# A change to a kernel

A Trainium2 kernel in raw Bass. Each change is traced through the code before it is run; then its result is given, and at the end why.

## The inputs

From the reference program:

~~~python
D_MODEL = 1024
BATCH = 1
SEQ = 512
DEPTH = 1
DEC_BATCH = 8
DEC_SEQ = 1
PAST_LEN = 2048
PAGE_SIZE = 128
SSD_EXPAND = 2
D_SSD = SSD_EXPAND * D_MODEL
SSD_HEAD_DIM = 64
SSD_HEADS = D_SSD // SSD_HEAD_DIM
SSD_GROUPS = 4
SSD_STATE = 128
CONV_WIDTH = 4
SSD_CHUNK = 128
D_XBC = D_SSD + 2 * SSD_GROUPS * SSD_STATE
ATT_HEAD_DIM = 64
ATT_SLOTS = 8
ATT_GROUPS = ((128, 1), (512, 4), (2048, 16))
N_ATT_GROUPS = 3
ATT_HEADS = ATT_SLOTS * N_ATT_GROUPS
D_ATT_QK = ATT_HEADS * ATT_HEAD_DIM
D_ATT = ATT_SLOTS * ATT_HEAD_DIM
ATT_SCALE = ATT_HEAD_DIM ** -0.5
ROPE_THETA = 10000.0
EPS = 1e-6
N_IN = D_SSD + D_XBC + SSD_HEADS + 3 * D_ATT_QK + D_ATT + 2 * D_MODEL
kernel_name = 'ssd_dilated_swa_gated_hybrid_step'
F32 = jnp.float32
_drawn_inputs = setup_inputs
def setup_inputs(seed: int = 0) -> dict:
    key = jax.random.key(seed)
    ks = jax.random.split(key, 24)
    nrm = jax.random.normal
    win_rows = [min(w, PAST_LEN) for (w, _) in ATT_GROUPS]
    dt0 = jnp.exp(jax.random.uniform(ks[0], (DEPTH, SSD_HEADS)) * (np.log(0.1) - np.log(0.001)) + np.log(0.001))
    return {
        'x_prompt': nrm(ks[1], (BATCH, SEQ, D_MODEL), F32),
        'x_sample': nrm(ks[2], (DEC_BATCH, DEC_SEQ, D_MODEL), F32),
        'state_conv': nrm(ks[3], (DEPTH, DEC_BATCH, CONV_WIDTH - 1, D_XBC), F32),
        'state_ssm': 0.1 * nrm(ks[4], (DEPTH, DEC_BATCH, SSD_HEADS, SSD_HEAD_DIM, SSD_STATE), F32),
        'cache_kv_w128': nrm(ks[5], (DEPTH, DEC_BATCH, win_rows[0], 2, ATT_SLOTS, ATT_HEAD_DIM), F32),
        'cache_kv_w512': nrm(ks[6], (DEPTH, DEC_BATCH, win_rows[1], 2, ATT_SLOTS, ATT_HEAD_DIM), F32),
        'cache_kv_w2048': nrm(ks[7], (DEPTH, DEC_BATCH, win_rows[2], 2, ATT_SLOTS, ATT_HEAD_DIM), F32),
        'norm_w': 1.0 + 0.02 * nrm(ks[8], (DEPTH, D_MODEL), F32),
        'w_in': nrm(ks[9], (DEPTH, D_MODEL, N_IN), F32) * D_MODEL ** -0.5,
        'conv_w': nrm(ks[10], (DEPTH, CONV_WIDTH, D_XBC), F32) * CONV_WIDTH ** -0.5,
        'conv_b': 0.01 * nrm(ks[11], (DEPTH, D_XBC), F32),
        'dt_bias': dt0 + jnp.log(-jnp.expm1(-dt0)),
        'a_log': jnp.log(jax.random.uniform(ks[12], (DEPTH, SSD_HEADS), F32, 1.0, 16.0)),
        'd_skip': 1.0 + 0.1 * nrm(ks[13], (DEPTH, SSD_HEADS), F32),
        'ssd_norm_w': 1.0 + 0.02 * nrm(ks[14], (DEPTH, D_SSD), F32),
        'q_norm_w': 1.0 + 0.02 * nrm(ks[15], (DEPTH, ATT_HEAD_DIM), F32),
        'k_norm_w': 1.0 + 0.02 * nrm(ks[16], (DEPTH, ATT_HEAD_DIM), F32),
        'w_ssd_br': nrm(ks[17], (DEPTH, D_SSD, D_MODEL), F32) * D_SSD ** -0.5,
        'w_att_br': nrm(ks[18], (DEPTH, D_ATT, D_MODEL), F32) * D_ATT ** -0.5,
        'w_out': nrm(ks[19], (DEPTH, D_MODEL, D_MODEL), F32) * D_MODEL ** -0.5,
    }
def setup_inputs(seed=0):
    import zlib
    import numpy as np
    out = dict(_drawn_inputs(seed))
    spreads = {}
    factors = {'conv_b': 3.33, 'ssd_norm_w': 5.87, 'q_norm_w': 8.0, 'k_norm_w': 3.327}
    for name, (base, spread) in spreads.items():
        noise = np.random.default_rng([zlib.crc32(name.encode()), seed]).standard_normal(out[name].shape)
        drawn = base * np.exp(spread * noise) if base else spread * noise
        out[name] = __import__('jax').numpy.asarray(drawn.astype(out[name].dtype))
    for name, factor in factors.items():
        out[name] = (out[name] * factor).astype(out[name].dtype)
    return out
~~~

## The kernel

This version passes the check below. Parts that the changes do not touch are left out, as marked.

~~~python
from contextlib import ExitStack
import numpy as np
import concourse.bass as bass
from concourse import mybir
F32 = mybir.dt.float32
F32R = mybir.dt.float32r
ALU = mybir.AluOpType
ACT = mybir.ActivationFunctionType
AX = mybir.AxisListType
P = 128
D = 1024
T = 512
B = 8
R = B + T
HALF = R // 2
KD = D // P
SLOT = 2048
NT = T // P
DSSD, GROUPS, NSTATE, HEADS = 2048, 4, 128, 32
DXBC = DSSD + 2 * GROUPS * NSTATE
UNITS = DSSD // P
PER_GROUP = UNITS // GROUPS
SLOTS, HD, NG = 8, 64, 3
DATT = SLOTS * HD
HP = SLOTS // 2
WINDOWS = (128, 512, 2048)
DILATIONS = (1, 4, 16)
EPS = 1e-6
EXP_LN = 6
SCALE = HD ** -0.5
TAPS = 4
XU = DXBC // P
S0 = TAPS - 1 + T
BUF = S0 + TAPS * B
CONV = BUF - (TAPS - 1)
CS = T + TAPS - 1
TAIL = (TAPS - 1) * (1 + B)
RING = 7
NKEYS = P
HALVES = 2 * NG
HC = DATT // 2
HH = SLOTS // 2
_SIZES = [DSSD, DXBC, HEADS, NG * DATT, NG * DATT, NG * DATT, DATT, D, D]
OFF = dict(zip(["z", "xbc", "dt", "q", "k", "v", "za", "gs", "ga"], np.cumsum([0] + _SIZES[:-1]).tolist()))
OFF_X, OFF_B, OFF_C = OFF["xbc"], OFF["xbc"] + DSSD, OFF["xbc"] + DSSD + GROUPS * NSTATE
def weight_items():
    items = [(s, x) for x in range(HALVES) for s in "qkv"]
    items += [("za", 0), ("za", 1), ("dt", 0)]
    for g in range(GROUPS):
        items.append(("bc", g))
        for j in range(2 * g, 2 * g + 2):
            items += [("x", j), ("z", j)]
    items += [("gs", j) for j in range(4)]
    for j in range(2):
        items += [("ga", 2 * j), ("ga", 2 * j + 1), ("ba", j)]
    items += [("bs", j) for j in range(KD)]
    items += [("wo", j) for j in range(4)]
    return items
ITEMS = weight_items()
ITEM_AT = {it: i for i, it in enumerate(ITEMS)}
POOL_SPLITS = ()
SPREAD_FIRST = 3
DT_AT = 5
HALF_DONE = (NG - 1) * B + B // 2 - 1
SLOT_ROWS = 2 * (NT + 1) + 4
SLOTS_S = 5
PHASE_ENDS = (5, 10, 13)
SHAPES = {"dt": (KD, P), "bs": (UNITS, P), "ba": (4, 512)}
def item_units(i):
    return tuple(range({"q": 0, "k": 0, "v": 0, "dt": 1, "bs": 1, "ba": 4}.get(ITEMS[i][0], 2)))
def plan():
    out = [("squares",), ("split", 0), ("init",)]
    def proj(*item, unit=None):
        i = ITEM_AT[item]
        if i + 1 < len(ITEMS) and not unit and ("split", i + 1) not in out:
            out.append(("split", i + 1))
        units = item_units(i) if unit is None else (unit,)
        out.append(("proj", i, units))
        return ("use", i, units)
    za_uses = []
    def whole(*item):
        out.append(proj(*item))
    def side_steps():
        at = {}
        for n in range(NG * SLOTS):
            x, m = divmod(n, HH)
            pair, e = divmod(m, 2)
            first = SLOT_ROWS * HALVES - 2 + 3 * pair if x == HALVES - 1 else SLOT_ROWS * (x + 1) + SLOT_ROWS // 2 * pair
            prev = 1 if n < SLOTS else 0
            steps = [("scores", 0)] + [("prev", 1)] * prev + [("exps", 1 + prev + e), ("probs", 2 + prev + e), ("values", 4 + prev)]
            for op, d in steps:
                at.setdefault(first + d, []).append((op, n))
        return at
    at = side_steps()
# ... lines 95 to 99 left out
        def step(op, ago):
            if 0 <= j - ago < len(rows):
                i, t = rows[j - ago]
                if ITEMS[i][0] != "v" and (op != "turn" or t < NT):
                    out.append((op, i, t))
# ... lines 105 to 124 left out
    for unit in range(2):
# ... lines 126 to 129 left out
    for d in range(late):
        out += za_steps[len(za_steps) * d // late:len(za_steps) * (d + 1) // late]
        slot(j + d)
    def tiles(item, unit):
        i = ITEM_AT[item]
        return [("proj", i, (unit,), k) for k in range(KD)], ("use", i, (unit,))
    n = B * NG
    out += [("barrier",)] + za_uses
    use = proj("za", 1, unit=0)
    out += [use, ("turnq",), ("merge",)]
    dt_tiles, _ = tiles(("dt", 0), 0)
    za_tiles, za_use = tiles(("za", 1), 1)
    bc_tiles, use = tiles(("bc", 0), 0)
    fill = dt_tiles + za_tiles
    for p in range(n // 2 + 1):
        if p < n // 2:
            out += [("key", 2 * p), ("key", 2 * p + 1)] + fill[2 * p:2 * p + 2]
        if 2 * p + 2 == len(fill):
            out += [za_use, ("split", ITEM_AT["bc", 0])]
        if p == 1:
            out.append(("mergeexps",))
        if p > 0:
            out.append(("score", p - 1))
        if DT_AT <= p < DT_AT + 3:
            out.append(("dt", p - DT_AT))
    out.append(("samplemax",))
    for i in range(SPREAD_FIRST):
        out.append(("spread", i))
    out += bc_tiles[:KD - 2] + [("sampleprobs", 0), ("sampleprobs", 1), ("selfprobs",), ("dt", 3), ("split", ITEM_AT["x", 0])]
    late = NG * HP - SPREAD_FIRST
    for i in range(n):
        out.append(("value", i))
        if i == 1:
            out.append(("ownvalues",))
        if i * late // n > (i - 1) * late // n:
            out.append(("spread", SPREAD_FIRST + i * late // n))
        if i == HALF_DONE + 1:
            out.append(("valuesum", 0))
    out += bc_tiles[KD - 2:] + [("valuesum", 1), ("gated",), ("barrier",), ("decays",)]
    for g in range(GROUPS):
        u = PER_GROUP * g
        if g > 0:
            use = proj("bc", g, unit=0)
            out += [("ssdS", u - 1), ("ssdE", u)]
        out.append(use)
        use = proj("bc", g, unit=1)
        out += [("ssdY", u - 1), ("ssdZ", u - 1)] if g > 0 else [("dtrows",)]
        out.append(use)
        use = proj("x", 2 * g, unit=0)
        out += [("bc", g), use]
        if g > 0:
            out.append(("gsquare", g - 1))
        use = proj("x", 2 * g, unit=1)
        if g > 0:
            out += [("ssdA", u)]
        else:
            out += [("ssdE", 0), ("ssdA", 0)]
        out.append(use)
        for kind, j in (("z", 2 * g), ("x", 2 * g + 1), ("z", 2 * g + 1)):
            use = proj(kind, j, unit=0)
            if g > 0 and u == PER_GROUP * g:
                _, i, units = out.pop()
                steps = [("proj", i, units, k) for k in range(KD)]
                out += steps[:KD // 2] + [("gnorm", g - 1)] + steps[KD // 2:]
            out += [("ssdS", u), ("ssdE", u + 1), use]
            use = proj(kind, j, unit=1)
            out += [("ssdY", u), ("ssdA", u + 1), ("ssdZ", u), use]
            u += 1
    use = proj("gs", 0, unit=0)
    out += [("ssdS", UNITS - 1), use]
    use = proj("gs", 0, unit=1)
    out += [("ssdY", UNITS - 1), ("ssdZ", UNITS - 1), use, ("gsquare", GROUPS - 1)]
    use = proj("gs", 1, unit=0)
    out += [use, ("gnorm", GROUPS - 1)]
    use = proj("gs", 1, unit=1)
    out += [use, ("barrier",), ("oparts",)]
    use = proj("gs", 2, unit=0)
# ... lines 207 to 211 left out
    for beat, (kind, j, unit) in enumerate(rest):
        use = proj(kind, j, unit=unit)
# ... lines 214 to 239 left out
PLAN = plan()
# ... lines 241 to 253 left out
ROW_RING = row_ring()
PW_NORM, PW_CONV = 0, KD
PW_CONVB = PW_CONV + XU * TAPS
PW_SNORM = PW_CONVB + XU
PW_D = PW_SNORM + UNITS
PW_DTB, PW_ALOG = PW_D + UNITS, PW_D + UNITS + 1
PW_QW = PW_ALOG + 1
PW_KW = PW_QW + HD
NPARAM = PW_KW + HD
C_ID, C_CAUSAL, C_PREV, C_STRIDED, C_TRI = 0, P, 2 * P, 3 * P, 4 * P
C_PLACE = 5 * P
RT = 2 * NT + 1
C_COS = C_PLACE + 2 * SLOTS * B - B
C_SIN = C_COS + RT * HD // 2
NCONST = C_SIN + RT * HD // 2
class Bank:
    def __init__(self, tile, filled, freed):
        self.tile, self.filled, self.freed = tile, filled, freed
        self.uses, self.frees = {}, 0
    def take(self, pe, key):
        assert key not in self.uses, key
        if self.frees:
            pe.wait_ge(self.freed, self.frees)
        self.uses[key] = len(self.uses) + 1
        self.frees += 1
    def full(self, eng, key):
        eng.wait_ge(self.filled, self.uses[key])
class Chain:
    def __init__(self, eng, sem):
        self.eng, self.sem, self.n = eng, sem, 0
    def link(self, ins):
        self.n += 1
        ins.then_inc(self.sem, 1)
        self.eng.wait_ge(self.sem, self.n)
class Arena:
    def __init__(self, nc, base, end):
        self.nc, self.at, self.end = nc, base, end
    def tile(self, name, shape, dt=F32):
        t = self.nc.alloc_sbuf_tensor_at(name, shape, dt, offset=self.at)
        self.at += (int(np.prod(shape[1:])) * 4 + 31) // 32 * 32
        assert self.at <= self.end, (name, self.at, self.end)
        return t
def hybrid_kernel(nc, xT, wpack, params, consts, sel_in, state_conv, ssm_in, caches,
                  y_out, tail_out, ssmp_out, kvp_out, ssms_out, kvs_out):
    ctx = ExitStack()
    with ctx:
        def sem(name):
            return ctx.enter_context(nc.semaphore(name))
        def sb(name, shape, dt=F32):
            return ctx.enter_context(nc.sbuf_tensor(name, shape, dt))
# ... lines 304 to 309 left out
        par = sb("par", [P, NPARAM])
# ... lines 311 to 320 left out
        a0 = Arena(nc, base, end)
        qS = a0.tile("qS", [B, 3, NG, T])
        oU = a0.tile("oU", [P, NG, HP, T])
        mst = a0.tile("mst", [P, NG, NT, SLOTS])
        lst = a0.tile("lst", [P, NG, NT, SLOTS])
        a1 = Arena(nc, a0.at, end)
        Sx = a1.tile("Sx", [P, 2, 2 * NT - 1, P])
        PT = a1.tile("PT", [P, 2, 2 * NT - 1, P])
        qT = a1.tile("qT", [P, 2, 2, T])
        kT = a1.tile("kT", [P, 2, 2, T])
        st = a1.tile("st", [P, NT, HC])
        vv = a1.tile("vv", [P, 2, NT, HC])
        ropeA = a1.tile("ropeA", [P, 2, RT, HD])
        ropeB = a1.tile("ropeB", [P, 2, RT, HD])
        vT = a1.tile("vT", [P, 2, T + B])
        sq = a1.tile("sq", [P, 2, HC])
        ss = a1.tile("ss", [P, 2, HH])
        rst = a1.tile("rst", [P, 2, HH])
        qn = a1.tile("qn", [P, 2, HC])
        t1 = a1.tile("t1", [P, 2, HC])
        t2 = a1.tile("t2", [P, 2, HC])
        l2 = a1.tile("l2", [P, 2, NT - 1])
        mx2 = a1.tile("mx2", [P, 2, NT - 1])
        nm = a1.tile("nm", [P, 2, NT])
        ai = Arena(nc, a0.at, end)
        xw = ai.tile("xw", [P, KD, R])
        xsq = ai.tile("xsq", [P, KD, R])
        rs = ai.tile("rs", [P, R])
        a2 = Arena(nc, a0.at, end)
        selR = a2.tile("selR", [SLOTS, HP, P], F32R)
        mH_ = a2.tile("mH_", [SLOTS, NG, T], F32R)
        mT = a2.tile("mT", [SLOTS, NG, T])
        lT = a2.tile("lT", [SLOTS, NG, T])
        mL_ = nc.alloc_sbuf_tensor_at("mL_", [SLOTS, NG, T], F32R, offset=a2.at - 4 * NG * T)
        merge_end_ = a2.at
        mm_ = a2.tile("mm_", [SLOTS, T])
        den = a2.tile("den", [SLOTS, T])
        dtmp = a2.tile("dtmp", [SLOTS, T])
        ring = a2.tile("ring", [P, RING, T])
        sel = nc.alloc_sbuf_tensor_at("sel", [SLOTS, HP, P], F32, offset=a2.at)
        acT = a2.tile("acT", [HEADS, R])
        decT = a2.tile("decT", [HEADS, R])
        dtT = a2.tile("dtT", [HEADS, R])
        dsS = a2.tile("dsS", [HEADS, 2 * B])
        VD = nc.alloc_sbuf_tensor_at("VD", [P, 2, T], F32, offset=a2.at)
        mtmp = nc.alloc_sbuf_tensor_at("mtmp", [P, T], F32, offset=a2.at + 8 * T)
        KT = a2.tile("KT", [P, 4, HP, NKEYS + 1])
        selfK = a2.tile("selfK", [P, NG * HP * B])
        zero = a2.tile("zero", [P, P])
        headm = a2.tile("headm", [P, SLOTS])
        rowm = a2.tile("rowm", [P, 2 * B])
        Ms = a2.tile("Ms", [P, 2])
        nMs = a2.tile("nMs", [P, 2])
        ls = a2.tile("ls", [P, 2])
        lr = a2.tile("lr", [P, 2])
        gta = a2.tile("gta", [P, R])
        zg = a2.tile("zg", [P, HP, R])
        score_end_ = a2.at
        qz = a2.tile("qz", [P, NG, B, HP * SLOTS])
        at = Arena(nc, merge_end_ - 8 * NG * T, merge_end_ - 4 * NG * T)
        onesm = at.tile("onesm", [HEADS, R])
        Acol = at.tile("Acol", [HEADS, 1])
        pS = at.tile("pS", [P, 2, NG * (NKEYS + 1)])
        ab = Arena(nc, merge_end_, merge_end_ + 4 * NG * T)
        dt0 = ab.tile("dt0", [HEADS, R])
        dt1 = ab.tile("dt1", [HEADS, R])
        pTs = ab.tile("pTs", [P, 2, NG, 4, SLOTS])
        SD = ab.tile("SD", [B, NG, SLOTS, B])
        pself = ab.tile("pself", [P, 2, NG, SLOTS])
        a3 = Arena(nc, base, end)
        ygn = a3.tile("ygn", [P, UNITS, R])
        ceil_ = a3.at
        XS = a3.tile("XS", [P, UNITS, B])
        ZS = a3.tile("ZS", [P, UNITS, B])
        BCS = a3.tile("BCS", [P, 2, GROUPS, B])
        dsb = a3.tile("dsb", [P, UNITS, 2 * B])
        gS = a3.tile("gS", [P, KD, R])
        Eb = nc.alloc_sbuf_tensor_at("Eb", [P, 2, 2, T], F32, offset=a3.at - 4 * 6 * R)
        kept_ = a3.at
        tail = a3.tile("tail", [P, XU, TAIL])
        buf = a3.tile("buf", [P, 2, BUF])
        cacc = a3.tile("cacc", [P, CONV])
        cth = a3.tile("cth", [P, CONV])
        wcv = a3.tile("wcv", [P, XU, TAPS + 1])
        BT = a3.tile("BT", [P, CONV])
        CT = a3.tile("CT", [P, CONV])
        xu = a3.tile("xu", [P, 3, CONV])
        Brm = a3.tile("Brm", [P, NT, P])
        CBm = a3.tile("CBm", [P, NT, P])
        zs = a3.tile("zs", [P, 2, R])
        ztn = a3.tile("ztn", [P, R])
        xdt = a3.tile("xdt", [P, NT, P])
        xdec = a3.tile("xdec", [P, NT, P])
        Lb = a3.tile("Lb", [P, 2, NT, P])
        dcol = a3.tile("dcol", [P, HEADS, NT])
        hst = a3.tile("hst", [P, 2, NT, P])
        dtrm = a3.tile("dtrm", [P, NT, 3, HEADS])
        nac = a3.tile("nac", [P, NT, HEADS])
        yb = a3.tile("yb", [P, T])
        sq2 = [nc.alloc_sbuf_tensor_at(f"sq2{i}", [P, T], F32, offset=kept_ - 4 * R * (2 - i)) for i in range(2)]
        sq2 += [a3.tile(f"sq2{i}", [P, T]) for i in range(2, PER_GROUP)]
        ac2 = a3.tile("ac2", [4 * HEADS, T], F32R)
        id2 = a3.tile("id2", [4 * HEADS, HEADS], F32R)
        stc = nc.alloc_sbuf_tensor_at("stc", [P, XU, B, TAPS - 1], F32, offset=max(a3.at, score_end_))
        ad = Arena(nc, base, ceil_)
        oddE = ad.tile("oddE", [HEADS, 2, HD])
        odd = ad.tile("odd", [HEADS, 2])
        own_pair = ad.tile("own_pair", [HEADS, UNITS])
        dsM = ad.tile("dsM", [HEADS, UNITS, 2 * B])
        dends = ad.tile("dends", [HEADS, HEADS, NT])
        grs = con[:, C_COS:C_COS + T]
        a4 = Arena(nc, kept_, end)
        oH = a4.tile("oH", [P, HP, R], F32R)
        oL = a4.tile("oL", [P, HP, R], F32R)
        mix = a4.tile("mix", [P, KD, R])
        late_ = a4.at
        Bsp = a4.tile("Bsp", [P, B, P])
        outer = a4.tile("outer", [P, B, P])
        sc = a4.tile("sc", [P, B, P])
        slots = [nc.alloc_sbuf_tensor_at(f"slot{i}", [P, B, P], F32, offset=oT_at + 4096 * i) for i in range(2)]
        slots += [a4.tile(f"slot{i}", [P, B, P]) for i in range(2, SLOTS_S)]
        XD = a4.tile("XD", [P, UNITS, B])
        cbp = a4.tile("cbp", [P, GROUPS, B])
        cbd = a4.tile("cbd", [P, GROUPS, B])
        y8 = a4.tile("y8", [P, UNITS, B])
        yt = a4.tile("yt", [P, UNITS, B])
        rs8 = a4.tile("rs8", [P, GROUPS, B])
# ... lines 448 to 453 left out
        banks = [Bank(ctx.enter_context(nc.psum_tensor(f"bank{i}", [P, 512], F32)),
# ... lines 455 to 477 left out
        S = {n: sem("s_" + n) for n in names}
        ends = {}
        def cm_units():
            out, c = {}, 0
            for i, it in enumerate(ITEMS):
                for s in item_units(i):
                    out[i, s] = c
                    c += 1
            return out
        CMU = cm_units()
        def cm_bank(i, s, hf):
            if ITEMS[i] == ("za", 0):
                return banks[((0, 1), (2, 6))[s][hf]]
            if (ITEMS[i], s) == (("za", 1), 0):
                return banks[3 + hf]
            return banks[2 * (CMU[i, s] % 2) + hf]
        def wslot(w, i):
            k, n = SHAPES.get(ITEMS[i][0], (KD, 2 * P))
            return w[:, i % 2, 0:k * n].rearrange("p (k n) -> p k n", k=k)
        def qk_count(i, t):
            return (2 * (i // 3) + i % 3) * (NT + 1) + t
        def kept_tiles(x):
            return (NT - 1,) if x < 2 else range(NT)
        def k_stores(t, x):
            return 16 * sum(t in kept_tiles(y) for y in range(x + 1))
        def v_stores(x):
            return 16 * sum(len(kept_tiles(y)) + 1 for y in range(x % 2, x + 1, 2))
        CV = {}
        for i, it in enumerate(ITEMS):
            for s in range(2):
                if it[0] == "bc":
                    CV[i, s] = (len(CV), UNITS + s * GROUPS + it[1])
                elif it[0] == "x":
                    CV[i, s] = (len(CV), 2 * it[1] + s)
        CV_BC = [CV[ITEM_AT["bc", g], 1][0] + 1 for g in range(GROUPS)]
        CV_X = [CV[ITEM_AT["x", u // 2], u % 2][0] + 1 for u in range(UNITS)]
        def pv_done(eng, n):
            banks[7].full(eng, ("O", n // 2))
        def row_bank(i, t):
            return banks[ROW_RING["row", i, t]]
        def col_bank(i, unit, hf):
            return banks[ROW_RING["col", i, unit, hf]]
        def turn_bank(i, unit):
            return banks[ROW_RING["vturn", i, unit]]
        def score_bank(n):
            return banks[3 + n % 2]
        def keys_done(n):
            return n + 1 if n < HALF_DONE else max(HALF_DONE + 1, n)
        def spread_bank(i):
            return banks[(0, 1, 4)[i % 3]]
        merge_banks = [banks[i] for i in (0, 2, 6, 1, 3, 7)]
        block = ctx.enter_context(nc.Block())
        @block.tensor
        def _(pe):
            nbar = [0]
            def barrier():
                nbar[0] += 1
                if nbar[0] < 3:
                    pe.drain().then_inc(S["phase_ended"], 1)
                    pe.wait_ge(S["phase_ended"], 5 * nbar[0])
            def row_columns(t):
                return slice(0, P) if t == NT else slice(B + P * t, B + P * (t + 1))
            def proj_cols(i, units, tile, kind, j):
                srcH, srcL = {"bs": (yH, yL), "ba": (oH, oL), "wo": (mH, mL)}.get(kind, (xH, xL))
                nk = SHAPES.get(kind, (KD,))[0]
                if kind == "ba":
                    pe.wait_ge(S["o_low_ready"], HP)
                for s in units:
                    bk = [cm_bank(i, s, hf) for hf in range(2)]
                    for hf in range(2):
                        if tile in (None, 0):
                            bk[hf].take(pe, ("cm", i, s, hf))
                    for k in range(nk) if tile is None else (tile,):
                        if kind == "bs" and j == 0:
                            pe.wait_ge(S["y_low_ready"], k + 1)
# ... lines 553 to 564 left out
            for step in PLAN:
# ... lines 566 to 698 left out
                elif op == "spread":
# ... lines 700 to 703 left out
                    pe.matmul(bk.tile[:, :], selR[:, hp, :], mH_[:, g, :], start=True, stop=False)
                    pe.matmul(bk.tile[:, :], selR[:, hp, :], mL_[:, g, :], start=False, stop=True).then_inc(bk.filled, 1)
                elif op == "key":
                    n = a[0]
# ... lines 708 to 748 left out
                elif op == "ownvalues":
                    pe.wait_ge(S["sample_probs_turned"], 3)
                    bk = banks[5]
                    bk.take(pe, ("so",))
# ... lines 753 to 757 left out
                elif op == "value":
# ... lines 759 to 763 left out
                    if n in (0, B // 2):
                        bk.take(pe, ("vs", c))
                        pe.matmul(bk.tile[:, :], zero[:, :], con[:, 0:T], start=True, stop=False, skip_group_check=True)
                        pe.wait_ge(S["sample_probs_turned"], c + 1)
                    pe.wait_ge(S[f"cache_loaded{m % RING}"], 16 * (m // RING + 1))
                    mm = pe.matmul(bk.tile[32 * r:32 * r + SLOTS, :], pTs[:, c, g, r, :], ring[:, m % RING, :],
# ... lines 770 to 889 left out
        def _(sp):
# ... lines 891 to 899 left out
            def shift(g, b, r, n):
                src = caches[g][b, r + 1:r + 1 + n].rearrange("r c -> (r c)").rearrange("(a x) -> a x", a=P)
                dst = kvs_out[g][b, r:r + n].rearrange("r c -> (r c)").rearrange("(a x) -> a x", a=P)
                sp.dma_start(dst, src).then_inc(S["cache_shifted"], 16)
            def load(i):
                it = ITEMS[i]
                if i >= 2:
                    sp.wait_ge(S["weight_low_ready"], i - 1)
                k, n = SHAPES.get(it[0], (KD, 2 * P))
                sp.dma_start(raw[:, i % 2, 0:k * n], wpack[i, :, 0:k * n]).then_inc(S[f"weights_loaded{i % 2}"], 16)
            per = -(-len(pieces) // (len(ITEMS) - 8))
            npieces = len(pieces)
            for step in PLAN:
                op, a = step[0], step[1:]
                if op == "barrier":
                    nbar += 1
                    if nbar < 3:
                        sp.drain().then_inc(S["phase_ended"], 1)
                        sp.wait_ge(S["phase_ended"], 5 * nbar)
                elif op == "init":
                    sp.dma_start(par[:, :], params).then_inc(S["tables_loaded"], 16)
                    sp.dma_start(con[:, :], consts).then_inc(S["tables_loaded"], 16)
                elif op == "split":
                    load(a[0])
                    for _ in range(0 if a[0] == 0 or ITEMS[a[0]][0] in ("za", "dt") else per):
                        if pieces:
                            shift(*pieces.pop(0))
                elif op == "merge":
                    sp.dma_start(sel[:, :, :], sel_in[0:SLOTS, 0:HP, :]).then_inc(S["selectors_loaded"], 16)
                elif op == "key" and a[0] < B * NG or op == "value":
                    g, b = divmod(a[0], B)
                    m = a[0] + (B * NG if op == "value" else 0)
                    c = T if op == "value" else 0
                    if RING <= m < B * NG + RING:
                        sp.wait_ge(S["keys_turned"], m - RING + 1)
                    elif m >= B * NG + RING:
                        sp.wait_ge(S["cached_v_used"], keys_done(m - B * NG - RING))
                    sp.dma_start(ring[:, m % RING, :], caches[g][b, 0:WINDOWS[g]:DILATIONS[g], c:c + T])\
                      .then_inc(S[f"cache_loaded{m % RING}"], 16)
                elif op == "valuesum" and a[0] == 0:
                    sp.wait_ge(S["sample_exps"], 2)
                    sp.dma_start(stc[:, :, :, :], state_conv).then_inc(S["conv_state_loaded"], 16)
                elif op == "sprep":
                    sp.wait_ge(S["o_low_ready"], HP)
                    for u in range(SLOTS_S):
                        sp.dma_start(slots[u][:, :, :], ssm_in[u]).then_inc(S[f"state_loaded{u}"], 16)
                elif op == "sload":
                    u = a[0]
                    if u >= SLOTS_S:
                        sp.wait_ge(S[f"state_kept{u % SLOTS_S}"], 16 * (u // SLOTS_S))
                        sp.dma_start(slots[u % SLOTS_S][:, :, :], ssm_in[u]).then_inc(S[f"state_loaded{u % SLOTS_S}"], 16)
                elif op == "ssdZ":
                    u = a[0]
                    sp.wait_ge(S["last_state_ready"], u + 1)
                    sp.dma_start(ssmp_out[u], hst[:, u % 2, NT - 1, :]).then_inc(S[f"state_stored{u % 2}"], 16)
# ... lines 955 to 976 left out
        def _(pool):
            nbar = 0
            outs = 0
            for step in PLAN:
                op, a = step[0], step[1:]
                if op == "barrier":
# ... lines 983 to 993 left out
                    pool.drain().then_inc(S["phase_ended"], 1)
                    pool.wait_ge(S["phase_ended"], PHASE_ENDS[nbar - 1])
                elif op == "use" and a[1][:1] == (0,) and ITEMS[a[0] + 1:][:1] and ITEMS[a[0] + 1][0] in POOL_SPLITS:
                    i = a[0] + 1
# ... lines 998 to 1058 left out
                elif op == "ssdA":
                    u = a[0]
                    pool.wait_ge(S["conv_ready"], CV_X[u])
                    nc.gpsimd.tensor_copy(XS[:, u, :], xu[:, u % 3, CS:CONV:TAPS]).then_inc(S["x_samples_kept"], 1)
                    for e in range(2):
                        n = 2 * u + e
                        pool.wait_ge(S["chunk_exps_ready"], n + 1)
                        nc.gpsimd.tensor_tensor(Eb[:, u % 2, e, :], Eb[:, u % 2, e, :], CT[:, 0:T], ALU.mult).then_inc(S["scaled_c_ready"], 1)
                elif op == "ssdZ":
                    u = a[0]
# ... lines 1069 to 1096 left out
        def _(act):
            nbar = 0
            ch = Chain(act, S["act_order"])
            A = nc.scalar.activation
            def cp(out, in_):
                return nc.scalar.copy(out, in_)
            def free(bk):
                act.sem_inc(bk.freed, 1)
            def both(i, s):
                for hf in range(2):
                    cm_bank(i, s, hf).full(act, ("cm", i, s, hf))
            def table(n):
                act.add_instruction(mybir.InstLoadActFuncSet(name=nc.get_next_instruction_name(), act_func_set_id=n, ins=[], outs=[]))
            table(EXP_LN)
            for step in PLAN:
                op, a = step[0], step[1:]
                if op == "barrier":
                    nbar += 1
                    act.drain().then_inc(S["phase_ended"], 1)
                    act.wait_ge(S["phase_ended"], PHASE_ENDS[nbar - 1])
                elif op == "squares":
                    for k in range(KD):
# ... lines 1119 to 1137 left out
                elif op == "use":
# ... lines 1139 to 1149 left out
                    elif it[0] in ("bc", "x"):
                        for s in a[1]:
# ... lines 1152 to 1154 left out
                            if n == 0:
                                act.wait_ge(S["conv_state_loaded"], 16)
                                act.wait_ge(S["conv_weights_ready"], 1)
                            else:
                                act.wait_ge(S["conv_ready"], n)
# ... lines 1160 to 1166 left out
                            cp(tail[:, cu, :].rearrange("p (b w) -> p b w", w=TAPS - 1),
                               bb[:, S0 - TAPS:BUF].rearrange("p (b w) -> p b w", w=TAPS)[:, :, 1:TAPS]).then_inc(S["conv_tail_kept"], 1)
                            A(cacc[:, :], bb[:, 0:CONV], ACT.Identity, bias=wcv[:, cu, TAPS:TAPS + 1], scale=wcv[:, cu, 0:1])\
                                .then_inc(S["conv_rows_placed"], 1)
# ... lines 1171 to 1281 left out
                elif op == "key" and a[0] < B * NG:
# ... lines 1283 to 1285 left out
                    if n >= 4:
                        act.wait_ge(S["keys_scored"], keys_done(n - 4))
                    cp(KT[:, n % 4, :, 0:NKEYS], bk.tile[:, :].rearrange("p (h k) -> p h k", h=HP)).then_inc(S["keys_turned"], 1)
                    act.wait_ge(S["keys_turned"], n + 1)
                    free(bk)
# ... lines 1291 to 1311 left out
                elif op == "dt" and a[0] == 0:
                    table(EXP_LN)
                    act.wait_ge(S["tables_loaded"], 32)
                    act.wait_ge(S["dt_operands"], 1)
                    A(Acol[:, :], par[0:HEADS, PW_ALOG:PW_ALOG + 1], ACT.Exp).then_inc(S["dt_activations"], 1)
                    A(dt1[:, :], dt1[:, :], ACT.Exp).then_inc(S["dt_activations"], 1)
                elif op == "dt" and a[0] == 1:
# ... lines 1319 to 1324 left out
                elif op == "dtrows":
                    act.wait_ge(S["ac_parts_ready"], 1)
                    cp(ac2[2 * HEADS:4 * HEADS, :], ac2[0:2 * HEADS, :].bitcast(F32)).then_inc(S["ac_parts_doubled"], 1)
                    banks[6].full(act, ("dends",))
                    A(dcol[:, :, :].rearrange("p h c -> p (h c)"), banks[6].tile[:, 0:HEADS * NT], ACT.Exp).then_inc(S["chunk_decays_kept"], 1)
                    act.wait_ge(S["chunk_decays_kept"], 1)
                    free(banks[6])
                elif op == "bc":
                    g = a[0]
                    banks[4].full(act, ("Brm", g))
                    if g > 0:
                        banks[4].full(act, ("st", 4 * g - 1))
                    cp(Brm[:, :, :], banks[4].tile[:, :].rearrange("p (c n) -> p c n", c=NT)).then_inc(S["b_rows_ready"], 1)
                    act.wait_ge(S["b_rows_ready"], g + 1)
                    free(banks[4])
# ... lines 1340 to 1415 left out
        def _(dve):
            nbar = 0
            ch = Chain(dve, S["dve_order"])
            V = nc.vector
            TT, TS, STT = V.tensor_tensor, V.tensor_scalar, V.scalar_tensor_tensor
            def free(bk):
                dve.sem_inc(bk.freed, 1)
            V.memset(mean_g[:, :], float(GROUPS) / DSSD)
            V.memset(ones[:, :], 1.0).then_inc(S["constants_set"], 1)
            V.memset(epsc[:, :], EPS).then_inc(S["constants_set"], 1)
            for step in PLAN:
                op, a = step[0], step[1:]
                if op == "barrier":
                    nbar += 1
                    dve.drain().then_inc(S["phase_ended"], 1)
                    dve.wait_ge(S["phase_ended"], PHASE_ENDS[nbar - 1])
                    if nbar == 2:
                        V.memset(buf[:, 0, 0:TAPS - 1], 0.0)
                        V.memset(buf[:, 1, 0:TAPS - 1], 0.0)
                        ch.link(TS(wcv[:, :, 0:TAPS], par[:, PW_CONV:PW_CONVB].rearrange("p (u w) -> p u w", w=TAPS), 0.5, None, ALU.mult))
                        ch.link(TS(wcv[:, :, TAPS:TAPS + 1], par[:, PW_CONVB:PW_SNORM].unsqueeze(2), 0.5, None, ALU.mult))
                        dve.sem_inc(S["conv_weights_ready"], 1)
                elif op == "squares":
                    for k in range(1, KD):
                        dve.wait_ge(S["rows_squared"], k + 1)
                        ins = TT(xsq[:, 0, :], xsq[:, 0, :], xsq[:, k, :], ALU.add)
                        if k < KD - 1:
                            ch.link(ins)
                    ins.then_inc(S["squares_added"], 1)
                elif op == "init":
                    dve.wait_ge(S["tables_loaded"], 32)
                    dve.wait_ge(S["row_scale_ready"], 1)
                    for k in range(KD + 2):
                        if k < KD:
                            STT(out=xw[:, k, :], in0=xw[:, k, :], scalar=par[:, PW_NORM + k:PW_NORM + k + 1], in1=rs[:, :],
                                op0=ALU.mult, op1=ALU.mult).then_inc(S["scaled_rows_ready"], 1)
                        if k >= 2:
                            dve.wait_ge(S["x_high_ready"], k - 1)
                            TT(xL[:, k - 2, :], xw[:, k - 2, :], xH[:, k - 2, :].bitcast(F32), ALU.subtract).then_inc(S["x_low_ready"], 1)
                elif op == "rope":
                    cos = con[:, C_COS:C_SIN].rearrange("p (t d) -> p t d", d=32)
                    sin = con[:, C_SIN:NCONST].rearrange("p (t d) -> p t d", d=32)
                    for si, w0 in enumerate((PW_QW, PW_KW)):
                        for x in range(2):
                            own = par[:, w0 + 32 * x:w0 + 32 * x + 32].unsqueeze(1).to_broadcast([P, RT, 32])
                            other = par[:, w0 + 32 * (1 - x):w0 + 32 * (1 - x) + 32].unsqueeze(1).to_broadcast([P, RT, 32])
                            ch.link(TT(ropeA[:, si, :, 32 * x:32 * x + 32], cos, own, ALU.mult))
                            ch.link(STT(out=ropeB[:, si, :, 32 * x:32 * x + 32], in0=sin, scalar=-1.0 if x == 0 else 1.0,
# ... lines 1464 to 1584 left out
                elif op == "norm":
# ... lines 1586 to 1592 left out
                    TT(qn[0:rows, n % 2, :].rearrange(hd, h=HH), bk.tile[0:rows, 0:HC].rearrange(hd, h=HH),
                       rst[0:rows, n % 2, :].unsqueeze(2).to_broadcast([rows, HH, HD]), ALU.mult).then_inc(S["qk_normed"], 1)
                    dve.wait_ge(S["qk_normed"], n + 1)
                    free(bk)
# ... lines 1597 to 1610 left out
                elif op == "scores":
# ... lines 1612 to 1625 left out
                    if g > 0:
                        TS(nm[:, n % 2, :], mst[:, g, :, h], -1.0, None, ALU.mult).then_inc(S["neg_max_ready"], 1)
                elif op == "prev":
                    n = a[0]
# ... lines 1630 to 1637 left out
                    ch.link(TT(mst[:, 0, 1:NT, n], mst[:, 0, 1:NT, n], mx2[:, n % 2, :], ALU.max))
                    TS(nm[:, n % 2, :], mst[:, 0, :, n], -1.0, None, ALU.mult).then_inc(S["neg_max_ready"], 1)
                elif op == "probs":
                    n = a[0]
# ... lines 1642 to 1703 left out
                elif op == "samplemax":
                    for c in range(2):
                        banks[6 + c].full(dve, ("sS", c))
                        ch.link(V.tensor_reduce(Ms[:, c:c + 1], banks[6 + c].tile[:, 0:NG * (NKEYS + 1)], AX.X, ALU.max))
                    TS(nMs[:, :], Ms[:, :], -SCALE, None, ALU.mult).then_inc(S["sample_exponents"], 1)
                elif op == "sampleprobs":
                    c = a[0]
# ... lines 1711 to 1719 left out
                    V.tensor_copy(pTs[:, c, :, :, :], bk.tile[:, 0:NG * P].rearrange("p (g r e) -> p g r e", g=NG, r=4)[:, :, :, 0:SLOTS])\
                        .then_inc(S["sample_probs_turned"], 1)
                    dve.wait_ge(S["sample_probs_turned"], c + 1)
                    free(bk)
                elif op == "selfprobs":
                    banks[5].full(dve, ("pB",))
                    n = NG * SLOTS
                    TT(SD[:, :, :, :].rearrange("p g h b -> p (g h) b"), con[0:B, C_ID:C_ID + B].unsqueeze(1).to_broadcast([B, n, B]),
                       banks[5].tile[0:B, 0:n].unsqueeze(2).to_broadcast([B, n, B]), ALU.mult).then_inc(S["sample_probs_turned"], 1)
                    dve.wait_ge(S["sample_probs_turned"], 3)
                    free(banks[5])
                elif op == "valuesum":
# ... lines 1732 to 1735 left out
                    STT(out=VD[:, c, :].rearrange(h3, h=SLOTS), in0=bk.tile[:, :].rearrange(h3, h=SLOTS), scalar=lr[:, c:c + 1],
                        in1=headm[:, :].unsqueeze(2).to_broadcast([P, SLOTS, HD]), op0=ALU.mult, op1=ALU.mult).then_inc(S["masked_parts_ready"], 1)
                    dve.wait_ge(S["masked_parts_ready"], c + 3)
                    free(bk)
# ... lines 1740 to 1752 left out
                elif op == "dt" and a[0] == 1:
                    dve.wait_ge(S["dt_activations"], 2)
                    TS(dtT[:, :], dt1[:, :], 1.0, None, ALU.add).then_inc(S["dt_operands"], 1)
                elif op == "dt" and a[0] == 2:
                    dve.wait_ge(S["dt_operands"], 2)
# ... lines 1758 to 1778 left out
                elif op == "decays":
# ... lines 1780 to 1789 left out
                    TT(dsM[:, :, :], dsS[:, :].unsqueeze(1).to_broadcast([HEADS, UNITS, 2 * B]),
                       own_pair[:, :].unsqueeze(2).to_broadcast([HEADS, UNITS, 2 * B]), ALU.mult).then_inc(S["ac_parts_ready"], 1)
                    TT(dends[:, :, :], con[0:HEADS, C_ID:C_ID + HEADS].unsqueeze(2).to_broadcast([HEADS, HEADS, NT]),
                       acT[:, P - 1:T:P].unsqueeze(1).to_broadcast([HEADS, HEADS, NT]), ALU.mult).then_inc(S["ac_parts_ready"], 1)
                elif op == "dtrows":
                    banks[4].full(dve, ("dtr",))
# ... lines 1796 to 1809 left out
                elif op == "ssdA":
# ... lines 1811 to 1826 left out
                    for e in range(2):
                        dve.wait_ge(S["decay_matrix_ready"], 2 * u + e + 1)
                        TT(Lb[:, e, :, :], Lb[:, e, :, :], CBm[:, :, :], ALU.mult).then_inc(S["masked_cb_ready"], 1)
                elif op == "ssdS":
                    u = a[0]
# ... lines 1832 to 1851 left out
                elif op == "ssdZ":
# ... lines 1853 to 1860 left out
                    dve.wait_ge(S["z_silu_ready"], u + 1)
                    STT(out=ygn[:, u, B:R], in0=yb[:, :], scalar=0.5, in1=zs[:, u % 2, B:R], op0=ALU.mult, op1=ALU.mult).then_inc(S["y_gated"], 1)
                elif op == "gnorm":
                    g = a[0]
# ... lines 1865 to 1906 left out
                elif op == "sfinal" and a[0] == 2:
                    ch.link(TT(y8[:, :, :], y8[:, :, :], par[:, PW_SNORM:PW_SNORM + UNITS].unsqueeze(2).to_broadcast([P, UNITS, B]), ALU.mult))
                    dve.wait_ge(S["sample_scale_ready"], 1)
                    TT(ygn[:, :, 0:B].rearrange(g4, g=GROUPS), y8[:, :, :].rearrange(g4, g=GROUPS),
                       rs8[:, :, :].unsqueeze(2).to_broadcast([P, GROUPS, PER_GROUP, B]), ALU.mult).then_inc(S["sample_y_ready"], 1)
                elif op == "parts":
                    u = a[0]
# ... lines 1914 to 1944 left out
def kernel(**inputs):
# ... lines 1946 to 1949 left out
    def rows_to_tiles(a, n):
        return np.ascontiguousarray(np.swapaxes(a.reshape(n, P, *a.shape[1:]), 0, 1))
# ... lines 1952 to 1974 left out
    par = np.zeros((P, NPARAM), f)
# ... lines 1976 to 2002 left out
    ap = {n: nc.dram_tensor(n, a.shape, F32, kind="ExternalInput").ap() for n, a in arrays.items()}
    ap.update({n: nc.dram_tensor(n, s, F32, kind="ExternalOutput").ap() for n, s in outs.items()})
# ... lines 2005 to 2020 left out
~~~

## The check

Each version is built for the chip and then run in the instruction-level simulator with its race detector on. The run must end, and the outputs must be finite and agree with the reference within bounds. A version can fail by a data race, a semaphore race, a deadlock, NaN or inf, wrong values, a read of memory that it has not written, or a refusal by the build. The simulator fills memory that was never written with NaN and refuses most reads of bytes that still belong to an earlier tile. The race detector takes semaphore waits and drains, with what follows from them, as order. Queue order serves between TensorE's matmuls and transposes, except in the row-tile case below; on another engine it does not order a compute instruction's write after an earlier compute instruction's read, whatever the distance. It also counts as data races, when nothing orders them, two engines on one PSUM bank and 32-partition quadrant, reads included; two matmuls from different row tiles of one tiling mode into one bank and quadrant; and two Pool instructions in which different Q7 cores both read or both write the same 16 partitions, the cores being counted from each operand's start partition. A wait on an engine's compute instruction covers its earlier compute instructions. Most reads of SBUF or PSUM bytes last written under another tensor's name are refused, padding included.

## Change 1, to the kernel above

~~~diff
--- before.py
+++ after.py
@@ -60,6 +60,7 @@
 ITEM_AT = {it: i for i, it in enumerate(ITEMS)}
 POOL_SPLITS = ()
 SPREAD_FIRST = 3
+C_USE = 20
 DT_AT = 5
 HALF_DONE = (NG - 1) * B + B // 2 - 1
 SLOT_ROWS = 2 * (NT + 1) + 4
@@ -155,7 +156,8 @@
     out.append(("samplemax",))
     for i in range(SPREAD_FIRST):
         out.append(("spread", i))
-    out += bc_tiles[:KD - 2] + [("sampleprobs", 0), ("sampleprobs", 1), ("selfprobs",), ("dt", 3), ("split", ITEM_AT["x", 0])]
+    out += bc_tiles + [("sampleprobs", 0), ("sampleprobs", 1), ("selfprobs",), ("dt", 3), ("split", ITEM_AT["x", 0]), ("convstate",)]
+    c_tiles, c_use = tiles(("bc", 0), 1)
     late = NG * HP - SPREAD_FIRST
     for i in range(n):
         out.append(("value", i))
@@ -163,18 +165,22 @@
             out.append(("ownvalues",))
         if i * late // n > (i - 1) * late // n:
             out.append(("spread", SPREAD_FIRST + i * late // n))
+        if i == 2:
+            out.append(use)
+        if i % 5 in (1, 3) and c_tiles:
+            out.append(c_tiles.pop(0))
+        if i == C_USE:
+            out.append(c_use)
         if i == HALF_DONE + 1:
             out.append(("valuesum", 0))
-    out += bc_tiles[KD - 2:] + [("valuesum", 1), ("gated",), ("barrier",), ("decays",)]
+    out += [("valuesum", 1), ("gated",), ("barrier",), ("decays",), ("dtrows",)]
     for g in range(GROUPS):
         u = PER_GROUP * g
         if g > 0:
             use = proj("bc", g, unit=0)
-            out += [("ssdS", u - 1), ("ssdE", u)]
-        out.append(use)
-        use = proj("bc", g, unit=1)
-        out += [("ssdY", u - 1), ("ssdZ", u - 1)] if g > 0 else [("dtrows",)]
-        out.append(use)
+            out += [("ssdS", u - 1), ("ssdE", u), use]
+            use = proj("bc", g, unit=1)
+            out += [("ssdY", u - 1), ("ssdZ", u - 1), use]
         use = proj("x", 2 * g, unit=0)
         out += [("bc", g), use]
         if g > 0:
@@ -351,7 +357,7 @@
         mH_ = a2.tile("mH_", [SLOTS, NG, T], F32R)
         mT = a2.tile("mT", [SLOTS, NG, T])
         lT = a2.tile("lT", [SLOTS, NG, T])
-        mL_ = nc.alloc_sbuf_tensor_at("mL_", [SLOTS, NG, T], F32R, offset=a2.at - 4 * NG * T)
+        mL_ = nc.alloc_sbuf_tensor_at("mL_", [SLOTS, NG, T], F32R, offset=a2.at - 8 * NG * T)
         merge_end_ = a2.at
         mm_ = a2.tile("mm_", [SLOTS, T])
         den = a2.tile("den", [SLOTS, T])
@@ -362,10 +368,6 @@
         decT = a2.tile("decT", [HEADS, R])
         dtT = a2.tile("dtT", [HEADS, R])
         dsS = a2.tile("dsS", [HEADS, 2 * B])
-        VD = nc.alloc_sbuf_tensor_at("VD", [P, 2, T], F32, offset=a2.at)
-        mtmp = nc.alloc_sbuf_tensor_at("mtmp", [P, T], F32, offset=a2.at + 8 * T)
-        KT = a2.tile("KT", [P, 4, HP, NKEYS + 1])
-        selfK = a2.tile("selfK", [P, NG * HP * B])
         zero = a2.tile("zero", [P, P])
         headm = a2.tile("headm", [P, SLOTS])
         rowm = a2.tile("rowm", [P, 2 * B])
@@ -373,20 +375,25 @@
         nMs = a2.tile("nMs", [P, 2])
         ls = a2.tile("ls", [P, 2])
         lr = a2.tile("lr", [P, 2])
+        VD = nc.alloc_sbuf_tensor_at("VD", [P, 2, T], F32, offset=a2.at)
+        SD = nc.alloc_sbuf_tensor_at("SD", [B, NG, SLOTS, B], F32, offset=a2.at + 4 * T)
+        pself = nc.alloc_sbuf_tensor_at("pself", [P, 2, NG, SLOTS], F32, offset=a2.at + 4 * T + 4 * NG * SLOTS * B)
+        turned_ = a2.at + 12 * T
+        mtmp = nc.alloc_sbuf_tensor_at("mtmp", [P, T], F32, offset=a2.at + 8 * T)
+        KT = a2.tile("KT", [P, 4, HP, NKEYS + 1])
+        selfK = a2.tile("selfK", [P, NG * HP * B])
         gta = a2.tile("gta", [P, R])
         zg = a2.tile("zg", [P, HP, R])
         score_end_ = a2.at
         qz = a2.tile("qz", [P, NG, B, HP * SLOTS])
-        at = Arena(nc, merge_end_ - 8 * NG * T, merge_end_ - 4 * NG * T)
+        at = Arena(nc, merge_end_ - 4 * NG * T, merge_end_)
         onesm = at.tile("onesm", [HEADS, R])
         Acol = at.tile("Acol", [HEADS, 1])
         pS = at.tile("pS", [P, 2, NG * (NKEYS + 1)])
         ab = Arena(nc, merge_end_, merge_end_ + 4 * NG * T)
         dt0 = ab.tile("dt0", [HEADS, R])
         dt1 = ab.tile("dt1", [HEADS, R])
-        pTs = ab.tile("pTs", [P, 2, NG, 4, SLOTS])
-        SD = ab.tile("SD", [B, NG, SLOTS, B])
-        pself = ab.tile("pself", [P, 2, NG, SLOTS])
+        pTs = nc.alloc_sbuf_tensor_at("pTs", [P, 2, NG, 4, SLOTS], F32, offset=a0.at - 8 * NG * NT * SLOTS)
         a3 = Arena(nc, base, end)
         ygn = a3.tile("ygn", [P, UNITS, R])
         ceil_ = a3.at
@@ -397,26 +404,30 @@
         gS = a3.tile("gS", [P, KD, R])
         Eb = nc.alloc_sbuf_tensor_at("Eb", [P, 2, 2, T], F32, offset=a3.at - 4 * 6 * R)
         kept_ = a3.at
+        Brm = a3.tile("Brm", [P, NT, P])
+        CBm = a3.tile("CBm", [P, NT, P])
+        yb = a3.tile("yb", [P, T])
+        assert a3.at >= merge_end_ - 4 * NG * T
         tail = a3.tile("tail", [P, XU, TAIL])
         buf = a3.tile("buf", [P, 2, BUF])
         cacc = a3.tile("cacc", [P, CONV])
         cth = a3.tile("cth", [P, CONV])
         wcv = a3.tile("wcv", [P, XU, TAPS + 1])
-        BT = a3.tile("BT", [P, CONV])
-        CT = a3.tile("CT", [P, CONV])
+        assert a3.at <= merge_end_ + 12 * T
         xu = a3.tile("xu", [P, 3, CONV])
-        Brm = a3.tile("Brm", [P, NT, P])
-        CBm = a3.tile("CBm", [P, NT, P])
         zs = a3.tile("zs", [P, 2, R])
         ztn = a3.tile("ztn", [P, R])
         xdt = a3.tile("xdt", [P, NT, P])
         xdec = a3.tile("xdec", [P, NT, P])
         Lb = a3.tile("Lb", [P, 2, NT, P])
-        dcol = a3.tile("dcol", [P, HEADS, NT])
         hst = a3.tile("hst", [P, 2, NT, P])
         dtrm = a3.tile("dtrm", [P, NT, 3, HEADS])
         nac = a3.tile("nac", [P, NT, HEADS])
-        yb = a3.tile("yb", [P, T])
+        dcol = a3.tile("dcol", [P, HEADS, NT])
+        assert a3.at <= turned_
+        a3.at = turned_
+        BT = a3.tile("BT", [P, CONV])
+        CT = a3.tile("CT", [P, CONV])
         sq2 = [nc.alloc_sbuf_tensor_at(f"sq2{i}", [P, T], F32, offset=kept_ - 4 * R * (2 - i)) for i in range(2)]
         sq2 += [a3.tile(f"sq2{i}", [P, T]) for i in range(2, PER_GROUP)]
         ac2 = a3.tile("ac2", [4 * HEADS, T], F32R)
@@ -524,7 +535,7 @@
         def keys_done(n):
             return n + 1 if n < HALF_DONE else max(HALF_DONE + 1, n)
         def spread_bank(i):
-            return banks[(0, 1, 4)[i % 3]]
+            return banks[((0, 1, 4) if i < SPREAD_FIRST else (4, 2, 3))[i % 3]]
         merge_banks = [banks[i] for i in (0, 2, 6, 1, 3, 7)]
         block = ctx.enter_context(nc.Block())
         @block.tensor
@@ -936,7 +947,7 @@
                         sp.wait_ge(S["cached_v_used"], keys_done(m - B * NG - RING))
                     sp.dma_start(ring[:, m % RING, :], caches[g][b, 0:WINDOWS[g]:DILATIONS[g], c:c + T])\
                       .then_inc(S[f"cache_loaded{m % RING}"], 16)
-                elif op == "valuesum" and a[0] == 0:
+                elif op == "convstate":
                     sp.wait_ge(S["sample_exps"], 2)
                     sp.dma_start(stc[:, :, :, :], state_conv).then_inc(S["conv_state_loaded"], 16)
                 elif op == "sprep":
@@ -1429,12 +1440,13 @@
                     nbar += 1
                     dve.drain().then_inc(S["phase_ended"], 1)
                     dve.wait_ge(S["phase_ended"], PHASE_ENDS[nbar - 1])
-                    if nbar == 2:
-                        V.memset(buf[:, 0, 0:TAPS - 1], 0.0)
-                        V.memset(buf[:, 1, 0:TAPS - 1], 0.0)
-                        ch.link(TS(wcv[:, :, 0:TAPS], par[:, PW_CONV:PW_CONVB].rearrange("p (u w) -> p u w", w=TAPS), 0.5, None, ALU.mult))
-                        ch.link(TS(wcv[:, :, TAPS:TAPS + 1], par[:, PW_CONVB:PW_SNORM].unsqueeze(2), 0.5, None, ALU.mult))
-                        dve.sem_inc(S["conv_weights_ready"], 1)
+                elif op == "convstate":
+                    dve.wait_ge(S["sample_probs_turned"], 3)
+                    V.memset(buf[:, 0, 0:TAPS - 1], 0.0)
+                    V.memset(buf[:, 1, 0:TAPS - 1], 0.0)
+                    ch.link(TS(wcv[:, :, 0:TAPS], par[:, PW_CONV:PW_CONVB].rearrange("p (u w) -> p u w", w=TAPS), 0.5, None, ALU.mult))
+                    ch.link(TS(wcv[:, :, TAPS:TAPS + 1], par[:, PW_CONVB:PW_SNORM].unsqueeze(2), 0.5, None, ALU.mult))
+                    dve.sem_inc(S["conv_weights_ready"], 1)
                 elif op == "squares":
                     for k in range(1, KD):
                         dve.wait_ge(S["rows_squared"], k + 1)
~~~

### Trace

1. The hunks, in order.
- `C_USE = 20`: new plan constant.
- Plan: all `bc_tiles` come before `sampleprobs`; new step `convstate`; `c_tiles`, `c_use` for ("bc",0) unit 1.
- Value loop: `use` at i=2, C tiles at i%5 in (1,3), `c_use` at i=20; `dtrows` follows `decays`; group 0 loses its bc steps.
- `mL_` moves from `lT` onto `mT`.
- a2 reordered; `SD`, `pself` overlay `VD[:,1]`; `turned_` is new.
- Arena `at` moves onto `lT`; `pTs` overlays `mst`.
- a3 reordered, with three new asserts; `BT`, `CT` sit at `turned_`.
- `spread_bank` uses (4,2,3) from i=3.
- The `stc` DMA moves to `convstate`.
- The `buf` memsets and `wcv` writes move to `convstate`, behind `sample_probs_turned >= 3`.

2. Do the asserts hold? Offsets are from `base`. a0: qS 18432, oU 24576, mst 384, lst 384, end 43776. a2: selR 2048 gives 45824; mH_ ends 51968; mT ends 58112; lT ends 64256 = `merge_end_`. a3: ygn 33280, XS 512, ZS 512, BCS 256, dsb 1024, gS 16640 give `kept_` 52224. Brm, CBm, yb add 6144: 58368 >= 58112 holds. BUF=547, CONV=544, TAIL=27. tail 2592 ends 60960; buf 4384 ends 65344; cacc ends 67520; cth ends 69696; wcv 480 ends 70176 <= 70400 holds.

3. Third assert. a2 continues: mm_, den, dtmp end 70400; ring ends 84736; acT, decT, dtT end 90976; dsS 64, zero 512, headm 32, rowm 64 and four 32-byte tiles give 91776. So `turned_` = 97920. a3 from 70176: xu 6528, zs 4160, ztn 2080, xdt 2048, xdec 2048, Lb 4096, hst 4096, dtrm 1536, nac 512, dcol 512 sum to 27616, giving 97792 <= 97920. It holds.

4. Top of the arena. KT is 8256 bytes and ends 100032; selfK ends 100416; gta ends 102496; zg ends 110816 = `score_end_`. BT is 97920..100096, CT ends 102272; sq2, ac2, id2 end 108544. `stc` stays at 110816, over `qz`, and a2's total is unchanged, so no growth.

5. Which phase-2 tensors lie under the conv tiles now written before barrier 2?
- tail 58368..60960: lT; onesm 58112..60192; Acol 60192..60224; pS 60224..63328.
- buf 60960..65344: lT, pS, mm_, dt0 (64256..66336).
- cacc 65344..67520 and cth 67520..69696: dt0, dt1 (66336..68416), and the merge tiles mm_, den, dtmp.
- wcv 69696..70176: dtmp.
- BT: KT tail and the first 64 bytes of selfK. CT: the rest of selfK and gta 100416..102272.

6. The DVE writes at `convstate`. `buf[:,0,0:3]` lies at 60960 and `buf[:,1,0:3]` at 63148, both inside pS. The three increments of `sample_probs_turned` come from DVE copies out of banks filled by TensorE turns; the printed `dve.wait_ge(S["sample_probs_turned"], c + 1)` and `..., 3)` then cover earlier DVE work. That orders these writes after the readers of pS. The readers of dtmp are left out; DVE readers fall under the same waits.

7. ScalarE at `use` (i=2, n == 0) waits `conv_state_loaded` 16 and `conv_weights_ready` 1. The latter follows two `ch.link` waits, which cover the DVE part of ("dt",3), placed just before `convstate`. So DVE reads of onesm, Acol, dt0, dt1 precede the writes of tail, buf and cacc. Do ScalarE's own reads of dt1 precede its cacc write by a wait? `A(dt1, dt1, Exp)` increments `dt_activations`, DVE waits 2 on it, and the chain above carries it. The ScalarE part of later dt steps is left out.

8. The `stc` DMA over `qz` keeps its wait `sample_exps >= 2`. That count is reached before `sampleprobs`, which precedes `convstate`, so SP cannot stall in a cycle; value loads queue behind it and are needed only afterwards.

9. BT over KT and selfK. KT is read by the score matmuls; `samplemax` waits `banks[6 + c].full`, ahead of the `conv_weights_ready` chain. BT's writer follows `conv_rows_placed`. Scores are therefore covered. Whether selfK is read later is in lines left out.

10. CT over gta. CT is written after `c_use` at i=20. gta sits beside `zg`, and `za_use` comes at 2p+2 = 16, p=7, well before. If gta is scratch for the za use, DVE or ScalarE chains cover it; if ("gated",) wrote it, CT would be destroyed. Those lines are left out. C_USE=20 comes after the last spread (step 11), which fits gta serving as spread scratch: a DVE write and read at spread 11, i=22 would overlap. Step 11 checks that index.

11. Spread positions: `late`=9, n=24; i*9//24 rises at i=0 (from -1 to 0), 3, 6, 8, 11, 14, 16, 19, 22. The spreads are 3+0 .. 3+8, so spread 11 falls at i=22. Step 10's remark is corrected: spread 11 comes after `c_use`. Spread scratch is named `mtmp` at 95872..97920, which ends exactly at `turned_`, so BT does not touch it. Nothing printed puts gta in a spread.

12. Banks. CMU: za0 0,1; za1 2,3; dt 4; bc0 unit 0 is 5, unit 1 is 6. `cm_bank` gives B banks 2,3 and C banks 0,1. B is taken at its k=0 tile after spreads 0..2 on banks 0,1,4, as before, and freed by the `use` at i=2. C takes banks 0,1 at i=1, after spreads 0,1 free them. C tiles fall at i=1,3,6,8,11,13,16,18: eight, all before 20. Late spreads: 3 on bank 4 (i=0), 4 on bank 2 (i=3), 5 on bank 3 (i=6). `Bank.take` waits for all earlier frees, and the B use at i=2 precedes them in plan order. No open group shares a bank with a spread. The banks of `value` and `sampleprobs` are left out; the earlier plan also held 2,3 open there and used 0,1 for spreads, so they avoided those.

13. Weight slots. ("bc",0) is item 21, slot 1; ("x",0) is item 22, slot 0, split before the loop. Slot 1 is next split at the first proj of ("x",0), after all C tiles. No overwrite shows.

14. `mL_` on mT and `at` on lT swap roles. The writer of mL_ and the merge reads of mT and lT are left out. Acol is written at ("dt",0), p=5, and onesm at ("dt",2), p=7, after `mergeexps` at p=1. If mL_ is formed from lT-held or mT-held values element for element, the swap changes which source is overwritten. This is an open risk that the printed lines do not settle. Brm, CBm, yb over mT are written only after barrier 2.

15. pTs (768 bytes) at 43008..43776 covers mst and lst, read by the merge turns. The writer waits for a TensorE-filled bank issued later; matmuls complete in program order, as the Trainium skill page "PSUM — Partial Sum Buffer" states. SD and pself at 93824..94784 lie in KT; `VD[:,1]` is written at `valuesum` 1, after a bank filled by matmuls later than `ownvalues`.

16. After barrier 2: acT, decT, dtT, dsS (84736..91040) now lie under xdt..hst (xdt 82944, xdec 84992, Lb 87040). `decays` and `dtrows` read them first; the xdec and Lb writers depend on x conv and dtrm. dsS lies under Lb and is read by the DVE `dsM` op, which increments `ac_parts_ready`. Earlier, `dtrows` followed a B use; now ac2 (106368 on) lies over zg only after the drain.

17. Weighing. The asserts pass with margins of 256, 224 and 128 bytes, and the printed waits close the conv tiles over pS and the dt tiles. No printed line yields a certain fault. The riskiest new accesses are the early writes of buf, tail and cacc over pS, onesm and dt1, closed by `dve.wait_ge(S["sample_probs_turned"], 3)` with `conv_weights_ready`. Possible faults are a race or foreign-name read at CT over gta, or at the mL_ swap, both in unseen lines. The forecast is a pass with modest confidence.

Verdict before the run: it passes the check (chance of passing: 50 in 100).

### Result

The version passed the check. It also gave the right result on a Trainium2 chip.

## Why change 1 passed

A near version failed with a data race:

~~~text
RaceCondition: Single-core race (core 0)
WRITE(cacc_119) without proper synchronization with prior op READ(mL__78) which is PE instruction #3082, but this WRITE is only synchronized with PE instructions through #3078.
Prior Instruction I-3845 :  PE Matmult out=[dt.float32@bank4_set:[[512, 128], [1, 512]]] in=[dt.float32r@mL__78_set:[[1536, 8], [1, 512]], dt.float32r@selR_74_set+128:[[512, 8], [1, 128]]] start_tensor_calc=False stop_tensor_calc=True tile_size=(32, 128) tile_position=(0, 0)  update:S[filled4]++1
[cut]
~~~

From that version to this one (the hunks that bear on the fault; 4 others are left out):

~~~diff
--- before.py
+++ after.py
@@ -358,5 +358,5 @@
         mT = a2.tile("mT", [SLOTS, NG, T])
         lT = a2.tile("lT", [SLOTS, NG, T])
-        mL_ = nc.alloc_sbuf_tensor_at("mL_", [SLOTS, NG, T], F32R, offset=a2.at - 4 * NG * T)
+        mL_ = nc.alloc_sbuf_tensor_at("mL_", [SLOTS, NG, T], F32R, offset=a2.at - 8 * NG * T)
         merge_end_ = a2.at
         mm_ = a2.tile("mm_", [SLOTS, T])
@@ -380,9 +376,16 @@
         ls = a2.tile("ls", [P, 2])
         lr = a2.tile("lr", [P, 2])
+        VD = nc.alloc_sbuf_tensor_at("VD", [P, 2, T], F32, offset=a2.at)
+        SD = nc.alloc_sbuf_tensor_at("SD", [B, NG, SLOTS, B], F32, offset=a2.at + 4 * T)
+        pself = nc.alloc_sbuf_tensor_at("pself", [P, 2, NG, SLOTS], F32, offset=a2.at + 4 * T + 4 * NG * SLOTS * B)
+        turned_ = a2.at + 12 * T
+        mtmp = nc.alloc_sbuf_tensor_at("mtmp", [P, T], F32, offset=a2.at + 8 * T)
+        KT = a2.tile("KT", [P, 4, HP, NKEYS + 1])
+        selfK = a2.tile("selfK", [P, NG * HP * B])
         gta = a2.tile("gta", [P, R])
         zg = a2.tile("zg", [P, HP, R])
         score_end_ = a2.at
         qz = a2.tile("qz", [P, NG, B, HP * SLOTS])
-        at = Arena(nc, merge_end_ - 8 * NG * T, merge_end_ - 4 * NG * T)
+        at = Arena(nc, merge_end_ - 4 * NG * T, merge_end_)
         onesm = at.tile("onesm", [HEADS, R])
         Acol = at.tile("Acol", [HEADS, 1])
@@ -404,4 +405,8 @@
         Eb = nc.alloc_sbuf_tensor_at("Eb", [P, 2, 2, T], F32, offset=a3.at - 4 * 6 * R)
         kept_ = a3.at
+        Brm = a3.tile("Brm", [P, NT, P])
+        CBm = a3.tile("CBm", [P, NT, P])
+        yb = a3.tile("yb", [P, T])
+        assert a3.at >= merge_end_ - 4 * NG * T
         tail = a3.tile("tail", [P, XU, TAIL])
         buf = a3.tile("buf", [P, 2, BUF])
~~~

The change moves group 0's conv `use` to value trip i=2, ahead of barrier 2, while eight spreads (i = 3, 6, 8, 11, 14, 16, 19, 22) still read `mH_` and `mL_`. The conv tiles must therefore avoid those bytes. Two lines keep that. `offset=a2.at - 8 * NG * T` puts `mL_` at 51968..58112 from `base`. `Brm`, `CBm` and `yb` placed first push `tail` to 58368, which `assert a3.at >= merge_end_ - 4 * NG * T` holds. `cacc` lands at 65344..67520.

In the near version `mL_` lay at 58112..64256 and `tail` began at `kept_` 52224, which puts `buf` at 54816..59200 and `cacc` at 59200..61376, inside `mL_`. The message names that pair: `WRITE(cacc_119)` against `READ(mL__78)`, PE #3082, a matmul into bank 4, with the writer synchronized only through #3078. That read is likely the `mL_` matmul of spread 3 at i=0.

The same offsets stand in the kernel before the change, where the barrier's `pe.drain()` and the `phase_ended` wait preceded the first conv `use`.

The rule comes from the check and the message: a write over bytes another engine reads needs a wait that covers the read. The Trainium skill page "Trainium Architecture — The Big Picture" calls unsynchronized access to shared memory a real hazard.

The trace in hindsight. Step 5 decided it: its map shows no conv tile over `mL_` or `mH_`, with step 2's 58368 >= 58112. The trace never named the spread reads as the reason, and step 14 treated the `mL_` move only as an open risk.

Step 11's range for `mtmp`, 95872..97920, recounts correctly and ends at `turned_`. Step 4 is right in its sums. Step 10 is false in "C_USE=20 comes after the last spread": spread 11 falls at i=22, after `c_use`, as step 11 then corrects. Step 16 overstates "under xdt..hst": `dsS` ends at 91040, inside `Lb` (87040..91136), and `hst` begins at 91136. Step 6 calls all three increments of `sample_probs_turned` copies, but the third comes from the `TT` multiply in `selfprobs`.

Steps 6, 9, 10, 12 and 14 rested on left-out lines; steps 10 and 11 guessed at `gta` and `mtmp`. The simulator pass settles, for the check, the doubts on CT over `gta`, `selfK` and the `mL_` swap.

To carry over. When a step moves ahead of a barrier in a kernel whose phases overlay one SBUF range, compute the byte range of every tile it writes and list the earlier phase's tensors there. Each must have its last reader covered by a wait or an explicit drain, or be kept out of that range, as `mH_` and `mL_` are here, whose readers were still to come later in the plan.
